# Four-layer hybrid forward pass: differential attention, pooling, SSM, sliding-window and forgetting attention

A Trainium2 kernel in Tile, and a series of changes to it. Each change is traced through the code, then its result is given.

The kernel keeps 512 tokens of width 1024 as eight feature tiles of `[P, S]` and runs two `layer1` layers, then two `layer2` layers that sum three gated branches in `mg`. Weights arrive as pieces of at most two K tiles: `wload` loads `raw` into one of three `wr` slots, ScalarE writes `H`, VectorE writes the remainder `L`, and TensorE forms three products per K tile in PSUM. Each norm sums squares in `acc`, and `finish_norm` turns them into the column factors `rc` and the broadcast tile `rB`. In `layer2`, `mix` runs the gates three chunks ahead of `project`, which multiplies the branch tiles `y` by rows of `w_proj_2`. The scheduler derives the waits from accesses to tiles, and a slot passes on only when all accessors of its earlier tile are done.

## The inputs

The reference program's inputs, by name, type and shape:

~~~text
x: float32 [1, 512, 1024]
norm1_g: float32 [2, 1024]
w_in: float32 [2, 1024, 6144]
q_norm_g: float32 [2, 128]
k_norm_g: float32 [2, 128]
lam_q1: float32 [2, 128]
lam_k1: float32 [2, 128]
lam_q2: float32 [2, 128]
lam_k2: float32 [2, 128]
subln_g: float32 [2, 256]
pool_w: float32 [2, 4, 256, 256]
pool_scale: float32 [2, 1024]
w_out: float32 [2, 1024, 1024]
norm2_g: float32 [2, 1024]
w_ffn_in: float32 [2, 1024, 5632]
w_ffn_out: float32 [2, 2816, 1024]
norm_w_2: float32 [2, 1024]
w_in_2: float32 [2, 1024, 12832]
conv_w_2: float32 [2, 4, 2048]
conv_b_2: float32 [2, 2048]
dt_bias_2: float32 [2, 16]
a_log_2: float32 [2, 16]
d_skip_2: float32 [2, 16]
ssm_norm_w_2: float32 [2, 1024]
sinks_2: float32 [2, 16]
f_bias_2: float32 [2, 16]
gate_bias_2: float32 [2, 3, 1024]
w_proj_2: float32 [2, 3, 1024, 1024]
w_out_2: float32 [2, 1024, 1024]
final_norm_w_2: float32 [1024]
~~~

## The kernel

This version passes the check below. Parts that the changes do not touch are left out, as marked.

~~~python
import math
from contextlib import ExitStack
import numpy as np
import concourse.bass as bass
import concourse.tile as tile
from concourse import mybir
F32 = mybir.dt.float32
F32R = mybir.dt.float32r
BF16 = mybir.dt.bfloat16
AF = mybir.ActivationFunctionType
ALU = mybir.AluOpType
AX = mybir.AxisListType.X
P = 128
S = 512
D = 1024
KT = D // P
TT = S // P
WK = 2
NG = 6
NA = 4
NT = 2
NSA = 3
EPS = 1e-6
NEG = -1e30
HID = 2816
FFN_GROUPS = ((0, 8), (8, 8), (16, 6))
def const_arrays():
# ... lines 28 to 30 left out
    def tables(theta, rot):
        inv = (f(theta) ** (-np.arange(0, rot, 2, dtype=f) / f(rot))).astype(f)
        ang = (tok[:, :, None] * inv[None, None, :]).astype(f)
        return np.cos(ang).astype(f), np.sin(ang).astype(f)
    c1, s1 = tables(500000.0, 32)
    c2, s2 = (np.tile(t.transpose(2, 1, 0).reshape(32, S), (4, 1)) for t in tables(10000.0, 64))
# ... lines 37 to 43 left out
    parts = [
        ("ident", np.eye(P)),
        ("triones", np.concatenate([(ar[:, None] <= ar[None, :]) * 1.0, np.ones((P, S - P))], 1)),
        ("strict", (ar[:, None] > ar[None, :]) * 1.0),
        ("chunk", np.concatenate([np.zeros((P, S - P)), chunk], 1)),
        ("band", np.concatenate([prev, causal], 1)),
# ... lines 50 to 57 left out
def offsets(parts):
    off, o = {}, 0
    for n, w in parts:
        off[n] = (o, w)
        o += w
    return off, o
CONST_COLS = [("ident", P), ("triones", S), ("oneh", 16), ("band", 2 * P),
              ("strict", P), ("c1", 64), ("s1", 64), ("inv", 16), ("chunk", S),
              ("c2", S), ("s2", S)]
CONST_OFF, CONST_N = offsets(CONST_COLS)
CONST_KEEP = CONST_OFF["strict"][0]
CONST_BLK1 = CONST_OFF["c1"][0]
CONST_SWA = CONST_OFF["c2"][0]
COL_COLS = [("n1", 16), ("n2", 16), ("nw", 16), ("fin", 8), ("pscale", 16), ("cw", 128), ("cb", 32),
            ("gb", 48), ("qg", 2), ("kg", 2), ("sub", 4), ("ssm", 16), ("lam", 8)]
COL_OFF, COL_N = offsets(COL_COLS)
ROW_COLS = [("qg", 64), ("kg", 64), ("dtf", 64), ("alog", 32), ("dskip", 32), ("sinks", 32)]
ROW_OFF, ROW_N = offsets(ROW_COLS)
def col_arrays(a):
    def cols(v):
        return v.reshape(-1, P).T
    qg, kg = a["q_norm_g"], a["k_norm_g"]
    one = np.ones((2, 32), np.float32)
    parts = {
        "n1": cols(a["norm1_g"]), "n2": cols(a["norm2_g"]), "nw": cols(a["norm_w_2"]),
        "fin": cols(a["final_norm_w_2"]), "pscale": cols(a["pool_scale"]),
        "cw": cols(a["conv_w_2"]), "cb": cols(a["conv_b_2"]), "gb": cols(a["gate_bias_2"]),
        "qg": np.concatenate([one, qg[:, 32:]], 1).T, "kg": np.concatenate([one, kg[:, 32:]], 1).T,
# ... lines 86 to 89 left out
def row_arrays(a):
    parts = {
        "qg": a["q_norm_g"][:, :32], "kg": a["k_norm_g"][:, :32],
        "dtf": np.concatenate([a["dt_bias_2"], a["f_bias_2"]], 1),
        "alog": a["a_log_2"], "dskip": a["d_skip_2"], "sinks": a["sinks_2"],
    }
    row = np.concatenate([parts[n].reshape(-1) for n, _ in ROW_COLS])
    return np.ascontiguousarray(np.broadcast_to(row, (P, ROW_N)))
SZ = (2048, 1024, 16, 1024, 256, 256, 1024, 1024, 1024, 1024, 16, 1024, 3072)
XBC, ZA, DT, BQ, BK, BV, BZ, CQ, CK, CV, CF, CZ, GT = (int(v) for v in np.cumsum((0,) + SZ)[:-1])
# ... lines 100 to 113 left out
W_TOTAL = 2 * (1024 * 6144 + 4 * 256 * 256 + 1024 * 1024 + 1024 * 5632 + 2816 * 1024
               + 1024 * (12832 + 96) + 3 * 1024 * 1024 + 1024 * 1024)
class Kernel:
    def __init__(self, tc, x, wts, consts, colsd, rowsd, out):
        self.tc, self.nc = tc, tc.nc
        self.x_d, self.w_d, self.c_d, self.col_d, self.row_d, self.out_d = x, wts, consts, colsd, rowsd, out
        self.plan, self.woff = [], 0
    def tt(self, out, a, b, op, eng=None):
        (eng or self.nc.vector).tensor_tensor(out, a, b, op=op)
    def mul(self, out, a, b, eng=None):
        self.tt(out, a, b, ALU.mult, eng)
    def add(self, out, a, b, eng=None):
        self.tt(out, a, b, ALU.add, eng)
    def sub(self, out, a, b, eng=None):
        self.tt(out, a, b, ALU.subtract, eng)
    def ts(self, out, a, s1, op0, s2=None, op1=None, eng=None):
        e = eng or self.nc.vector
        if s2 is None:
            e.tensor_scalar(out, a, s1, None, op0=op0)
        else:
            e.tensor_scalar(out, a, s1, s2, op0=op0, op1=op1)
    def stt(self, out, a, s, b, op0, op1):
        self.nc.vector.scalar_tensor_tensor(out, a, s, b, op0=op0, op1=op1)
    def masked(self, out, nm, sc, mask, scale, init=3e38):
        self.nc.vector.tensor_tensor_reduce(out=out, in0=sc, in1=mask, scale=-scale, scalar=init,
                                            op0=ALU.add, op1=ALU.min, accum_out=nm)
    def act(self, out, a, f, **kw):
        self.nc.scalar.activation(out, a, f, **kw)
    def mm(self, out, l, r, start, stop):
        self.nc.tensor.matmul(out, l, r, start=start, stop=stop)
    def mm3(self, out, l, r, start, stop):
        self.mm(out, l[0], r[0], start, False)
        self.mm(out, l[0], r[1], False, False)
        self.mm(out, l[1], r[0], False, stop)
    def pair(self, pool, shape, tag, bufs=1):
        return [pool.tile(shape, F32R, tag=tag + n, name=tag + n, bufs=bufs) for n in "HL"]
    def split_v(self, pool, pss, n, tag):
        v = self.pair(pool, [P, TT, n], "v")
        for i, ps in enumerate(pss):
            t = pool.tile([P, 2, n], F32, tag=tag, name="vt")
            self.mul(t, ps, self.rc[:, 2 * i:2 * i + 2].unsqueeze(2).to_broadcast([P, 2, n]))
            self.split_to(*(x[:, 2 * i:2 * i + 2] for x in v), t)
        return v
    def tr(self, out, a):
        self.nc.tensor.transpose(out, a, self.ident)
    def rpow(self, out, a):
        n = a.shape[-1]
        self.tt(out, a, self.mhalf[:, :n], ALU.pow, self.nc.gpsimd)
    def col(self, name, i):
        o, _ = COL_OFF[name]
        return self.cols[:, o + i:o + i + 1]
    def row(self, name, i, n):
        o, _ = ROW_OFF[name]
        return self.rows[:, o + i * n:o + (i + 1) * n]
    def cst(self, name):
        o, n = CONST_OFF[name]
        if o >= CONST_BLK1:
            return self.consts1[:, o - CONST_BLK1:o - CONST_BLK1 + n]
        return self.consts[:, o:o + n]
    def split(self, src, scale=None):
        H = self.act_p.tile([P, S], F32R, tag="act", name="aH")
        L = self.act_p.tile([P, S], F32R, tag="act", name="aL")
        self.split_to(H, L, src, scale)
        return H, L
    def split_to(self, H, L, src, scale=None):
        if scale is None:
            self.act(H, src, AF.Copy)
            self.sub(L, src, H.bitcast(F32))
        else:
            self.act(H, src, AF.Copy, scale=scale)
            self.stt(L, src, scale, H.bitcast(F32), ALU.mult, ALU.subtract)
    def wload(self, name, idx, rows, nr, ranges, width):
        n = P * nr * width
# ... lines 187 to 189 left out
        raw = self.wr_p.tile([P, WK, 256], F32, tag="wr", name="wr")
        H = self.wh_p.tile([P, WK, 256], F32R, tag="wH", name="wH")
        L = self.wl_p.tile([P, WK, 256], F32R, tag="wL", name="wL")
        raw, H, L = (t[:, :nr, :width] for t in (raw, H, L))
        self.nc.sync.dma_start(raw, src)
        self.act(H, raw, AF.Copy)
        self.sub(L, raw, H.bitcast(F32))
        return H, L
    def halves(self, name, idx, r0, nk, ranges, width=256):
        k0 = 0
        while k0 < nk:
            n = min(WK, nk - k0)
            if callable(r0):
                rows = [seg for k in range(k0, k0 + n) for seg in r0(k)]
            else:
                rows = [(r0 + k0 * P, n * P)]
            yield k0, n, self.wload(name, idx, rows, n, ranges, width)
            k0 += n
    def proj_b(self, name, idx, ranges, acts, width=256, r0=0, late=0):
        nk = len(acts)
        w = list(self.halves(name, idx, r0, nk, ranges, width))
        out = [self.ps_mm.tile([P, S], F32, tag="mm", name="mmb") for _ in range(width // P)]
        for lo, hi in ((0, nk - late), (nk - late, nk)):
            for j, ps in enumerate(out):
                sl = slice(j * P, (j + 1) * P)
                for k0, n, (H, L) in w:
                    for k in range(n):
                        kk = k0 + k
                        if lo <= kk < hi:
                            xH, xL = acts[kk]
                            self.mm(ps, H[:, k, sl], xH, kk == 0, False)
                            self.mm(ps, H[:, k, sl], xL, False, False)
                            self.mm(ps, L[:, k, sl], xH, False, kk == nk - 1)
        return out
    def proj_a(self, name, idx, ranges, acts):
# ... lines 225 to 228 left out
        for i in range(2):
            ps = self.ps_mm.tile([P, 2, 256], F32, tag="mm", name="mma")
            for k0, n, (H, L) in w:
                for k in range(n):
                    xH, xL = acts[k0 + k]
                    kk = k0 + k
                    for t in range(2):
                        sl = slice((2 * i + t) * P, (2 * i + t + 1) * P)
                        self.mm(ps[:, t], xH[:, sl], H[:, k, :], kk == 0 and t == 0, False)
                        self.mm(ps[:, t], xL[:, sl], H[:, k, :], False, False)
                        self.mm(ps[:, t], xH[:, sl], L[:, k, :], False, kk == nk - 1 and t == 1)
            out.append(ps)
        return out
    def begin_norm(self, gname, layer, quick=False):
        self.quick = quick
        self.norm = (gname, layer)
        self.xg = []
        self.acc = self.nrm_p.tile([P, S], F32, tag="acc", name="acc")
    def finish_x(self, k, x, need_split=True, store=False):
        gname, layer = self.norm
        if store:
            self.nc.sync.dma_start(self.xs_d[k], x)
        if need_split:
            self.xg.append(self.split(x, self.col(gname, layer * KT + k)))
        if k == 0:
            self.act(self.acc, x, AF.Square)
        else:
            sq = self.nrm_p.tile([P, S], F32, tag="sq", name="sq")
            self.act(sq, x, AF.Square)
            self.add(self.acc, self.acc, sq, None if self.quick else self.nc.gpsimd)
        if k == KT - 1:
            self.finish_norm()
    def finish_norm(self):
        ps = self.ps_tp.tile([P, S], F32, tag="tp", name="ssq")
        for t in range(TT):
            self.mm(ps[:, t:t + 1], self.acc[:, t * P:(t + 1) * P], self.ones[:, :1], True, True)
        ms = self.nrm_p.tile([P, TT], F32, tag="ms", name="ms")
        self.ts(ms, ps[:, :TT], 1.0 / D, ALU.mult, EPS, ALU.add)
        self.rc = self.nrm_p.tile([P, TT], F32, tag="rc", name="rc", bufs=2)
        self.rpow(self.rc, ms)
        self.rh = self.nrm_p.tile([P, TT], F32, tag="rh", name="rh", bufs=2)
        self.ts(self.rh, self.rc, 0.5, ALU.mult)
        dg = self.nrm_p.tile([P, TT, P], F32, tag="sq", name="dg")
        self.mul(dg, self.ident.unsqueeze(1).to_broadcast([P, TT, P]),
                 self.rc.unsqueeze(2).to_broadcast([P, TT, P]))
        pb = self.ps_tp.tile([P, S], F32, tag="tp", name="rB_ps")
        self.mm(pb, self.ones, dg.rearrange("p t c -> p (t c)"), True, True)
        self.rB = self.nrm_p.tile([P, S], F32, tag="rB", name="rB", bufs=2)
        self.act(self.rB, pb, AF.Copy)
    def setup(self, ctx):
        tc, nc = self.tc, self.nc
        pool = lambda n, b, **kw: ctx.enter_context(tc.tile_pool(name=n, bufs=b, **kw))
        cp = pool("const", 1)
        self.cp = cp
        self.act_p = pool("actp", 33)
        self.wr_p, self.wh_p, self.wl_p = pool("wrp", 3), pool("whp", 6), pool("wlp", 6)
        self.nrm_p = pool("nrm", 1)
        self.ps_mm = pool("psmm", 3, space=bass.MemoryType.PSUM)
        self.ps_sc = pool("pssc", 2, space=bass.MemoryType.PSUM)
        self.ps_tp = pool("pstp", 3, space=bass.MemoryType.PSUM)
        self.xs_d = nc.dram_tensor("x_mid", (KT, P, S), F32, kind="Internal").ap()
        self.cols = cp.tile([P, COL_N], F32, name="cols")
        n1 = COL_OFF["n1"][1]
        nc.sync.dma_start(self.cols[:, :n1], self.col_d[:, :n1])
        self.ones = cp.tile([P, P], F32, name="ones")
        nc.vector.memset(self.ones, 1.0)
        self.act(self.ones, self.ones, AF.Copy)
    def setup2(self, wp):
        tc, nc, cp = self.tc, self.nc, self.cp
        n1 = COL_OFF["n1"][1]
        nc.sync.dma_start(self.cols[:, n1:], self.col_d[:, n1:])
        o, n = COL_OFF["pscale"]
        self.ts(self.cols[:, o:o + n], self.cols[:, o:o + n], 0.5, ALU.mult)
        self.consts1 = wp.tile([P, CONST_SWA - CONST_BLK1], F32, name="consts1")
        nc.sync.dma_start(self.consts1, self.c_d[:, CONST_BLK1:CONST_SWA])
        self.consts = cp.tile([P, CONST_KEEP], F32, name="consts")
        nc.sync.dma_start(self.consts, self.c_d[:, :CONST_KEEP])
        self.rows = cp.tile([P, ROW_N], F32, name="rows")
        nc.sync.dma_start(self.rows, self.row_d)
        self.ident = self.cst("ident")
        self.mhalf = cp.tile([P, 16], F32, name="mhalf")
        nc.vector.memset(self.mhalf, -0.5)
        self.identb = cp.tile([P, P], BF16, name="identb")
        nc.vector.tensor_copy(self.identb, self.ident)
        self.causal = cp.tile([P, P], BF16, name="causal")
        self.strict = cp.tile([P, P], F32R, name="strictr")
        self.oneh = cp.tile([64, 16], F32R, name="onehr")
        strict = self.wr_p.tile([P, WK, 256], F32, tag="wr", name="strict")[:, 0, :P]
        nc.sync.dma_start(strict, self.c_d[:, CONST_KEEP:CONST_BLK1])
        nc.vector.tensor_copy(self.causal, self.cst("band")[:, P:])
        nc.scalar.activation(self.strict, strict, AF.Copy)
        nc.scalar.activation(self.oneh, self.cst("oneh")[:64], AF.Copy)
        o, n = COL_OFF["cw"]
        n2 = n + COL_OFF["cb"][1] + COL_OFF["gb"][1]
        self.ts(self.cols[:, o:o + n2], self.cols[:, o:o + n2], 0.5, ALU.mult)
        for l in range(2):
            o = COL_OFF["sub"][0] + 2 * l
            lam_init = 0.8 - 0.6 * math.exp(-0.3 * l)
            self.ts(self.cols[:, o:o + 2], self.cols[:, o:o + 2], 0.5 * (1.0 - lam_init), ALU.mult)
    def layer1(self, l, wp):
# ... lines 329 to 332 left out
        pr = wp.tile([P, 2], F32, tag="lpr", name="lpr")
        self.mul(pr, self.cols[:, lo:lo + 4:2], self.cols[:, lo + 1:lo + 4:2])
        pl = self.ps_tp.tile([P, S], F32, tag="tp", name="lam_ps")
        self.mm(pl[:, :2], self.ones, pr, True, True)
        el = wp.tile([P, 2], F32, tag="lel", name="lel")
        self.act(el, pl[:, :2], AF.Exp)
        self.nlam = wp.tile([P, 1], F32, tag="nlam", name="nlam")
        self.ts(self.nlam, el[:, 1:2], el[:, 0:1], ALU.subtract, -lam_init, ALU.add)
        self.rot = {}
        for q in ("qg", "kg"):
            g = self.row(q, l, 32)
            A = wp.tile([P, TT, 2, 16], F32, tag="rA" + q, name="rA")
            B = wp.tile([P, TT, 2, 16], F32, tag="rB" + q, name="rBt")
            gb = g.rearrange("p (u c) -> p u c", u=2)
            for u in range(2):
# ... lines 348 to 350 left out
                s = self.cst("s1").rearrange("p (t c) -> p t c", t=TT)
                self.mul(A[:, :, u], c, gu, nc.gpsimd)
                self.mul(B[:, :, u], s, go, nc.gpsimd)
            self.ts(B[:, :, 0], B[:, :, 0], -1.0, ALU.mult, eng=nc.gpsimd)
            self.rot[q] = (A, B)
        r2 = wp.tile([P, TT], F32, tag="r2", name="r2")
# ... lines 357 to 373 left out
        hn = self.xg
        rB = self.rB
        for gi, (h0, nh) in enumerate(FFN_GROUPS):
            last = gi == len(FFN_GROUPS) - 1
            hid = []
            for i in range(nh):
                c = (h0 + i) * P
                pg, pu = self.proj_b("w_ffn_in", l, [(c, P), (HID + c, P)], hn)
                t = wp.tile([P, S], F32, tag="g", name="ff_t", bufs=2)
                u = wp.tile([P, S], F32, tag="p0", name="ff_u", bufs=2)
                th = wp.tile([P, S], F32, tag="p1", name="ff_th", bufs=2)
                self.mul(t, pg, rB)
                self.act(th, t, AF.Tanh, scale=0.5)
                self.mul(u, pu, rB)
                self.stt(t, th, 1.0, t, ALU.add, ALU.mult)
                self.stt(u, u, 0.5, t, ALU.mult, ALU.mult)
                hid.append(self.split(u))
            if last:
                self.begin_norm(*(("n1", 1) if l == 0 else ("nw", 0)))
            for c in range(4):
                for j, ps in enumerate(self.proj_b("w_ffn_out", l, [(c * 256, 256)], hid, r0=h0 * P)):
# ... lines 395 to 398 left out
    def qk1(self, l, h, which):
        wp, nc = self.wp, self.nc
        base = 1024 if which == "qg" else 2048
        ps = self.proj_a("w_in", l, [(base + h * 256, 256)], self.xg)
        ss = wp.tile([P, TT, 2], F32, tag="qss", name="qss", bufs=2)
        for i in range(2):
            sq = wp.tile([P, 4, P], F32, tag="qsq", name="qsq")
# ... lines 406 to 408 left out
        rq = wp.tile([P, TT, 2], F32, tag="rq", name="rq", bufs=2)
# ... lines 410 to 413 left out
        qn = wp.tile([P, TT, 2, P], F32, tag="qn", name="qn")
# ... lines 415 to 419 left out
        A, B = self.rot[which]
        m = wp.tile([P, TT, 2, 32], F32, tag="rm", name="rm")
        n = wp.tile([P, TT, 2, 32], F32, tag="rn", name="rn")
# ... lines 423 to 428 left out
        for c in range(2):
            pt = self.ps_tp.tile([P, S], F32, tag="tp", name="qT_ps")
# ... lines 431 to 436 left out
    def attn1(self, l, h):
# ... lines 438 to 443 left out
        on = wp.tile([P, TT, 256], F32, tag="on", name="on")
        for i in range(TT):
            N = (i + 1) * P
            mx = wp.tile([P, 2], F32, tag="mx", name="mx", bufs=3)
            sm = wp.tile([P, 2], F32, tag="sm", name="sm", bufs=3)
            pt = []
            for c in range(2):
                sc = self.ps_sc.tile([P, S], F32, tag="sc", name="sc")
                self.mm3(sc[:, :N], [t[:, i * P:N] for t in q[c]], [t[:, :N] for t in k[c]], True, True)
                p = wp.tile([P, S], F32, tag=f"p{c}", name="p", bufs=2)
# ... lines 454 to 460 left out
            tp = self.ps_tp.tile([P, S], F32, tag="tp", name="aT_ps")
# ... lines 462 to 465 left out
            av = self.ps_tp.tile([P, S], F32, tag="tp", name="av")
            for j in range(i + 1):
                self.mm3(av[:, :256], [t[:, j * P:(j + 1) * P] for t in aT], [t[:, j] for t in v], j == 0, j == i)
            ss = wp.tile([P, 2], F32, tag="oss", name="oss", bufs=2)
            jk = wp.tile([P, 256], F32, tag="ojk", name="ojk")
            self.act(jk, av[:, :256], AF.Square, accum_out=ss[:, 0:1])
            self.ts(ss[:, 0:1], ss[:, 0:1], 1.0 / 256, ALU.mult, EPS, ALU.add)
            self.rpow(ss[:, 1:2], ss[:, 0:1])
            self.act(on[:, i], av[:, :256], AF.Copy, scale=ss[:, 1:2])
        Ts = []
        for j in range(2):
            tp = self.ps_tp.tile([P, S], F32, tag="tp", name="oT_ps")
            for t in range(TT):
                self.tr(tp[:, t * P:(t + 1) * P], on[:, t, j * P:(j + 1) * P])
            T = wp.tile([P, S], F32, tag=f"Ts{j}", name="Ts", bufs=2)
            self.act(T, tp, AF.Copy, scale=self.col("sub", 2 * l + j))
            Ts.append(T)
        return Ts
    def merge1(self, l, h, Ts):
        wp, nc = self.wp, self.nc
        rB = self.rB
        w = 2 << h
        pooled = []
        for j, ps in enumerate(self.proj_b("w_in", l, [(h * 256, 256)], self.xg)):
            u = wp.tile([P, 16 + S], F32, tag="u", name="u", bufs=2)
            nc.gpsimd.memset(u[:, :16], 0.0)
            self.mul(u[:, 16:], ps, rB)
            src = u
            sh = 1
            while sh < w:
                o = wp.tile([P, 16 + S], F32, tag="ws", name="ws", bufs=2)
                lo = 2 * sh - 1
                self.add(o[:, lo:], src[:, lo:], src[:, lo - sh:16 + S - sh], nc.gpsimd)
                src = o
                sh *= 2
            pl = wp.tile([P, S], F32, tag="g", name="pl", bufs=2)
            self.stt(pl, src[:, 16:], 1.0 / w, u[:, 16:], ALU.mult, ALU.subtract)
            self.mul(src[:, 16:16 + w], src[:, 16:16 + w], self.cst("inv")[:, :w], nc.gpsimd)
            self.sub(pl[:, :w], src[:, 16:16 + w], u[:, 16:16 + w], nc.gpsimd)
            pooled.append(self.split(pl))
        Ps = []
        for j, ps in enumerate(self.proj_b("pool_w", (l, h), [(0, 256)], pooled)):
            o = wp.tile([P, S], F32, tag=f"Ps{j}", name="Ps")
            self.act(o, ps, AF.Copy, scale=self.col("pscale", l * KT + 2 * h + j))
            Ps.append(o)
        merged = []
        for base, dst in ((4096, Ps), (5120, Ts)):
            for j, ps in enumerate(self.proj_b("w_in", l, [(base + h * 256, 256)], self.xg)):
                g = wp.tile([P, S], F32, tag="g", name="g", bufs=2)
                self.mul(g, ps, rB)
                self.act(g, g, AF.Tanh, scale=0.5)
                self.stt(dst[j], g, 1.0, dst[j], ALU.add, ALU.mult)
        for j in range(2):
            self.add(Ps[j], Ps[j], Ts[j], nc.gpsimd)
            merged.append(self.split(Ps[j]))
        return merged
    def layer2(self, l, bp):
        tc = self.tc
        self.mg = bp.tile([P, KT, S], F32, tag="mg", name="mg")
        with tc.tile_pool(name=f"br0_{l}", bufs=1) as wp:
            self.wp = wp
            y = self.branch_ssm(l, bp)
        with tc.tile_pool(name=f"gate_{l}", bufs=NG) as gp:
            self.mix(l, 0, y, gp)
            for i, branch in ((1, self.branch_swa), (2, self.branch_fox)):
                with tc.tile_pool(name=f"br{i}_{l}", bufs=1) as wp:
# ... lines 532 to 535 left out
    def mix(self, l, i, y, gp):
        gate = {}
        ahead = NG // 2
        for c in range(4 + ahead):
            if c < 4:
                gate[c] = ([gp.tile([P, S], F32, tag="G", name="G") for _ in range(2)] if i else
                           [self.mg[:, 2 * c], self.mg[:, 2 * c + 1]])
                self.gates(l, i, c, gate[c])
            if c >= ahead:
                self.project(l, i, c - ahead, y, gate[c - ahead])
    def out2(self, l, gp):
        merged = []
        for n in range(KT):
            merged.append(self.split(self.mg[:, n], 0.5))
        self.begin_norm(*(("nw", 1) if l == 0 else ("fin", 0)), quick=l == 1)
        xs = []
        for c in range(4):
            for j, ps in enumerate(self.proj_b("w_out_2", l, [(c * 256, 256)], merged)):
                n = 2 * c + j
                if l == 0:
                    x = gp.tile([P, S], F32, tag="G", name="x")
                else:
                    x = self.act_p.tile([P, S], F32, tag="act", name="x")
                self.nc.sync.dma_start(x, self.xs_d[n])
                xs.append(x)
                self.add(x, ps, x)
                self.finish_x(n, x, need_split=l == 0, store=l == 0)
        return xs
    def branch_ssm(self, l, bp):
        self.steps2(l, bp)
        return [t for g in range(4) for t in self.mamba(l, g)]
    def branch_swa(self, l, bp):
        self.nsink = self.wp.tile([P, 32], F32, tag="nsink", name="nsink")
        o, n = ROW_OFF["sinks"]
        self.ts(self.nsink, self.rows[:, o:o + n], -1.0, ALU.mult)
        self.rope_tables()
        self.swa_kv(l)
        return [t for pr in range(2) for t in self.swa(l, pr)]
    def branch_fox(self, l, bp):
        self.fox_cum(l)
        return [t for g in range(4) for t in self.fox(l, g)]
    def gates(self, l, i, c, dst):
        for j, ps in enumerate(self.proj_b("w_in_2", l, [(GT + i * D + c * 256, 256)], self.xg)):
            self.mul(dst[j], ps, self.rB)
            self.act(dst[j], dst[j], AF.Tanh, scale=0.5, bias=self.col("gb", (l * 3 + i) * KT + 2 * c + j))
    def project(self, l, i, c, y, gate):
        r0 = 0
        if i == 1:
            r0 = lambda k: [((k // 4 * 8 + k % 4) * 64, 64), ((k // 4 * 8 + 4 + k % 4) * 64, 64)]
        for j, ps in enumerate(self.proj_b("w_proj_2", (l, i), [(c * 256, 256)], y, r0=r0)):
            n = 2 * c + j
            self.stt(gate[j], gate[j], 1.0, ps, ALU.add, ALU.mult)
            if i:
                self.add(self.mg[:, n], self.mg[:, n], gate[j], self.nc.gpsimd)
    def steps2(self, l, bp):
        wp, nc = self.wp, self.nc
        ps, = self.proj_b("w_in_2", l, [(DT, 16), (CF, 16)], self.xg, width=P)
        raw = wp.tile([P, S], F32, tag="xs", name="raw", bufs=2)[:32]
        self.mul(raw, ps[:32], self.rB[:32])
        tp = self.ps_tp.tile([P, S], F32, tag="tp", name="dt_ps")
        for t in range(TT):
            nc.tensor.transpose(tp[:, t * 32:(t + 1) * 32], raw[:, t * P:(t + 1) * P], self.ident[:32, :32])
        x = wp.tile([P, TT, 32], F32, tag="dtx", name="dtx")
        self.add(x, tp[:, :128].rearrange("p (t h) -> p t h", t=TT),
                 self.row("dtf", l, 32).unsqueeze(1).to_broadcast([P, TT, 32]))
        u = wp.tile([P, TT, 32], F32, tag="dtu", name="dtu")
        z = wp.tile([P, TT, 32], F32, tag="dtz", name="dtz")
        w = wp.tile([P, TT, 32], F32, tag="dtw", name="dtw")
        self.act(u, x, AF.Abs)
        self.act(u, u, AF.Exp, scale=-1.0)
        self.ts(z, u, 2.0, ALU.add)
        nc.vector.reciprocal(z, z)
        self.mul(z, z, u)
        self.mul(w, z, z)
        self.ts(u, w, 1.0 / 19, ALU.mult)
        for n in (17, 15, 13, 11, 9, 7, 5, 3):
            self.stt(u, u, 1.0 / n, w, ALU.add, ALU.mult)
        self.stt(u, u, 1.0, z, ALU.add, ALU.mult)
        dt = wp.tile([P, TT, 16], F32, tag="dt", name="dt")
        self.ts(dt, x[:, :, :16], 0.0, ALU.max)
        self.stt(dt, u[:, :, :16], 2.0, dt, ALU.mult, ALU.add)
        lf = bp.tile([P, TT, 64], F32, tag="lf", name="lf")
        nc.gpsimd.memset(lf, 0.0)
        self.ts(lf[:, :, :16], x[:, :, 16:], 0.0, ALU.min)
        self.stt(lf[:, :, :16], u[:, :, 16:], -2.0, lf[:, :, :16], ALU.mult, ALU.add)
        nc.vector.tensor_copy(lf[:, :, 32:48], lf[:, :, :16])
        a = wp.tile([P, 16], F32, tag="sa", name="sa")
        self.act(a, self.row("alog", l, 16), AF.Exp)
        ad = wp.tile([P, TT, 16], F32, tag="ad", name="ad")
        self.stt(ad, dt, -1.0, a.unsqueeze(1).to_broadcast([P, TT, 16]), ALU.mult, ALU.mult)
        aH = wp.tile([P, TT, 16], F32R, tag="aH", name="adH")
        aL = wp.tile([P, TT, 16], F32R, tag="aL", name="adL")
        self.split_to(aH, aL, ad)
        tp = self.ps_tp.tile([P, S], F32, tag="tp", name="ecum_ps")
        adf = ad.rearrange("p t h -> p (t h)")
        self.mm(tp[:, :64], self.cst("triones")[:, :P], adf, True, True)
        self.mm(tp[:, 64:128], self.ones, adf, True, True)
        ec = wp.tile([P, 2, TT, 16], F32, tag="ec", name="ec")
        self.act(ec.rearrange("p u t h -> p (u t h)"), tp[:, :128], AF.Exp)
        self.dt, self.aH, self.aL, self.ecum, self.dec, self.lf = dt, aH, aL, ec[:, 0], ec[:, 1], lf
    def conv(self, l, ps, ti, out):
        wp, nc = self.wp, self.nc
        u = wp.tile([P, 4 + S], F32, tag="cu", name="cu", bufs=2)
        nc.gpsimd.memset(u[:, :4], 0.0)
        self.mul(u[:, 4:], ps, self.rB)
        a = wp.tile([P, S], F32, tag="ca", name="ca", bufs=2)
        cw = lambda j: self.col("cw", (l * 4 + j) * 16 + ti)
        self.act(a, u[:, 4:], AF.Identity, scale=cw(3), bias=self.col("cb", l * 16 + ti))
        for j in range(3):
            self.stt(a, u[:, 1 + j:1 + j + S], cw(j), a, ALU.mult, ALU.add)
        self.act(out, a, AF.Tanh)
        self.stt(out, out, 1.0, a, ALU.add, ALU.mult)
    def mamba(self, l, g):
        wp, nc = self.wp, self.nc
# ... lines 650 to 652 left out
        xdt = wp.tile([P, TT, 256], F32, tag="xdt", name="xdt", bufs=2)
        y = wp.tile([P, TT, 256], F32, tag="y", name="y", bufs=2)
        pss = self.proj_b("w_in_2", l, [(XBC + g * 256, 256)], self.xg)
        dsk = self.row("dskip", l, 16)
        for j, ps in enumerate(pss):
            xs = wp.tile([P, S], F32, tag="xs", name="xs", bufs=2)
            self.conv(l, ps, 2 * g + j, xs)
            tp = self.ps_tp.tile([P, S], F32, tag="tp", name="xs_ps")
            for t in range(TT):
                self.tr(tp[:, t * P:(t + 1) * P], xs[:, t * P:(t + 1) * P])
            h = h0 + 2 * j
            src = tp.rearrange("p (t h d) -> p t h d", t=TT, h=2)
# ... lines 665 to 670 left out
        bmT = wp.tile([P, S], F32, tag="bmT", name="bmT", bufs=2)
        cmT = wp.tile([P, S], F32, tag="cmT", name="cmT", bufs=2)
        self.conv(l, pss[0], 8 + g, bmT)
        self.conv(l, pss[1], 12 + g, cmT)
        tp = self.ps_tp.tile([P, S], F32, tag="tp", name="bm_ps")
        for t in range(TT):
            self.tr(tp[:, t * P:(t + 1) * P], bmT[:, t * P:(t + 1) * P])
        bm = wp.tile([P, TT, P], F32, tag="bm", name="bm", bufs=2)
        self.act(bm.rearrange("p t n -> p (t n)"), tp, AF.Copy)
        z = wp.tile([P, TT, 256], F32, tag="z", name="z", bufs=2)
        for i, ps in enumerate(self.proj_a("w_in_2", l, [(ZA + g * 256, 256)], self.xg)):
# ... lines 682 to 686 left out
        ss = wp.tile([P, TT, 2], F32, tag="gss", name="gss", bufs=2)
        prev = None
        for c in range(TT):
            cs = slice(c * P, (c + 1) * P)
            Ms = []
            for nm, src in (("MH", self.aH), ("ML", self.aL)):
                M = wp.tile([P, 4, P], F32R, tag=nm, name=nm)
                self.mul(M, tri4, src[:, c, h0:h0 + 4].bitcast(F32).unsqueeze(2).to_broadcast([P, 4, P]), nc.gpsimd)
                Ms.append(M)
            seg = self.ps_sc.tile([P, S], F32, tag="sc", name="seg")
            for i, M in enumerate(Ms):
                self.mm(seg, self.strict, M.rearrange("p h l -> p (h l)"), i == 0, i == 1)
            E = wp.tile([P, 4, P], F32, tag="E", name="E", bufs=2)
            self.act(E.rearrange("p h l -> p (h l)"), seg, AF.Exp)
            cb = self.ps_tp.tile([P, S], F32, tag="tp", name="cb")
            self.mm(cb[:, :P], bmT[:, cs], cmT[:, cs], True, True)
            cbm = wp.tile([P, P], F32, tag="cbm", name="cbm", bufs=2)
            self.mul(cbm, cb[:, :P], tri)
            G = wp.tile([P, 4, P], F32, tag="G", name="G", bufs=2)
            self.mul(G, E, cbm.unsqueeze(1).to_broadcast([P, 4, P]))
            yp = self.ps_sc.tile([P, S], F32, tag="sc", name="yp")
            for h in range(4):
                self.mm(yp[:, h * 64:(h + 1) * 64], G[:, h], xdt[:, c, h * 64:(h + 1) * 64], True, True)
            if c:
                self.mm(yp[:, 256:], cmT[:, cs], prev, True, True)
                yo = wp.tile([P, 256], F32, tag="yo", name="yo", bufs=2)
# ... lines 713 to 715 left out
            if c < TT - 1:
                xw = wp.tile([P, 256], F32, tag="xw", name="xw")
                self.mul(xw.rearrange("p (h d) -> p h d", h=4), xdt[:, c].rearrange("p (h d) -> p h d", h=4),
                         E[:, :, P - 1:P].to_broadcast([P, 4, 64]), nc.gpsimd)
                st = self.ps_tp.tile([P, S], F32, tag="tp", name="st")
                self.mm(st[:, :256], bm[:, c], xw, True, True)
                new = wp.tile([P, 256], F32, tag="prev", name="prev", bufs=2)
# ... lines 723 to 731 left out
            jk = wp.tile([P, 256], F32, tag="yo", name="jk", bufs=2)
# ... lines 733 to 737 left out
        for j in range(2):
            tp = self.ps_tp.tile([P, S], F32, tag="tp", name="yT_ps")
# ... lines 740 to 743 left out
    def rope_tables(self):
        self.rope = []
        for n in ("c2", "s2"):
            t = self.wp.tile([P, S], F32, tag="r" + n, name="r" + n)
            o, w = CONST_OFF[n]
            self.nc.sync.dma_start(t, self.c_d[:, o:o + w])
            self.mul(t, t, self.rB, self.nc.gpsimd)
            self.rope.append(t)
    def rope_split(self, pss):
# ... lines 753 to 755 left out
        for a, b, op in ((0, 1, ALU.subtract), (1, 0, ALU.add)):
            m = wp.tile([P, S], F32, tag="m", name="m")
            n = wp.tile([P, S], F32, tag="n", name="n")
# ... lines 759 to 765 left out
    def gather(self, dst, row, parts, part, h):
        for k in range(2):
            self.nc.sync.dma_start(dst[row + 32 * k:row + 32 * k + 32].bitcast(F32),
                                   parts[k][part][32 * h:32 * h + 32].bitcast(F32))
    def swa_kv(self, l):
# ... lines 771 to 773 left out
        self.kH = [wp.tile([P, S], F32R, tag=f"kH{i}", name="kH") for i in range(4)]
        self.kL = [wp.tile([P, S], F32R, tag=f"kL{i}", name="kL") for i in range(2)]
# ... lines 776 to 779 left out
        self.v = wp.tile([P, TT, 256], F32, tag="v", name="v")
# ... lines 781 to 783 left out
    def swa(self, l, pr):
        wp, nc = self.wp, self.nc
        out = []
        for jp in range(2):
# ... lines 788 to 791 left out
            A = [wp.tile([P, 2, S], F32R, tag="A", name="A", bufs=NSA) for _ in range(2)]
# ... lines 793 to 799 left out
            ts_ = [wp.tile([P, S], F32, tag=f"t{j}", name="t") for j in range(2)]
            for i in range(TT):
                N = P if i == 0 else 256
# ... lines 803 to 805 left out
                for kv in range(2):
                    h0 = 8 * pr + 4 * kv + 2 * jp
                    sc = self.ps_sc.tile([P, 2, 256], F32, tag="sc", name="sc")
# ... lines 809 to 814 left out
                    st = wp.tile([P, 3, 2], F32, tag="st", name="st", bufs=4)
                    nm, es, sm = (st[:, k] for k in range(3))
                    sk = self.row("sinks", l, 16)[:, h0:h0 + 2]
                    p = wp.tile([P, 2, 256], F32, tag="p", name="p", bufs=3)
# ... lines 819 to 830 left out
                    tp = self.ps_tp.tile([P, 2, 2, P], F32, tag="tp", name="pT_ps")
# ... lines 832 to 834 left out
                    t = wp.tile([P, 2, 2, P], F32, tag="pT", name="pT", bufs=2)
                    self.act(t[:, :nb], tp[:, :nb], AF.Copy)
                    pT.append(t)
                av = self.ps_tp.tile([P, 2, P], F32, tag="tp", name="av")
# ... lines 839 to 848 left out
    def silu_b(self, ps, j, tag="th"):
        wp = self.wp
        zr = wp.tile([P, S], F32, tag=f"w{j}", name="zr", bufs=2)
        th = wp.tile([P, S], F32, tag=tag, name="th")
        self.mul(zr, ps, self.rB)
        self.act(th, zr, AF.Tanh, scale=0.5)
        self.stt(zr, th, 1.0, zr, ALU.add, ALU.mult)
        return zr
    def fox_cum(self, l):
        wp, nc = self.wp, self.nc
        ps = self.ps_tp.tile([64, S], F32, tag="tp", name="cum_ps")
        tri = self.cst("triones")
        for t in range(TT):
            self.mm(ps[:, t * P:], self.lf[:, t], tri[:, :S - t * P], t == 0, t == TT - 1)
        hl = wp.tile([64, S], F32R, tag="cumHL", name="cumHL")
        tmp = wp.tile([64, S], F32R, tag="th", name="cumH")
        self.act(tmp, ps, AF.Copy)
        self.act(hl[:32], ps[:32], AF.Copy)
        self.sub(hl[32:], ps[32:], tmp[32:].bitcast(F32))
        self.cum = hl
    def fox_qk(self, l, c):
        wp, nc = self.wp, self.nc
        A, B1 = [], []
        for which, ps in zip("qk", self.proj_b("w_in_2", l, [(CQ + c, P), (CK + c, P)], self.xg)):
            t = wp.tile([P, S], F32, tag="t", name="qk")
            tH = wp.tile([P, S], F32R, tag="tH", name="qkH")
            if which == "q":
                tL = wp.tile([P, S], F32R, tag="tL", name="qL")
            else:
                tL = wp.tile([P, S], F32R, tag="B2", name="kL", bufs=2)
            self.mul(t, ps, self.rB)
            self.split_to(tH, tL, t)
            for h in range(2):
                hs = slice(64 * h, 64 * h + 64)
                os = slice(64 - 64 * h, 128 - 64 * h)
                tag, other, dst = ("A", tL, A) if which == "q" else ("B1", tH, B1)
                d = wp.tile([P, S], F32R, tag=tag, name=tag, bufs=NA)
                nc.sync.dma_start(d[hs].bitcast(F32), tH[hs].bitcast(F32))
                nc.sync.dma_start(d[os].bitcast(F32), other[hs].bitcast(F32))
                dst.append(d)
        return A, B1, tL
    def fox(self, l, g):
        wp, nc = self.wp, self.nc
        c0 = g * 256
        v = wp.tile([P, TT, 256], F32, tag="v", name="v")
# ... lines 894 to 898 left out
        for j in range(2):
            A, B1, kL = self.fox_qk(l, c0 + j * P)
            CB = []
            for h in range(2):
                hd = 4 * g + 2 * j + h
                cb = self.ps_tp.tile([P, S], F32, tag="tp", name="cumB_ps")
                self.mm(cb, self.oneh[:, hd:hd + 1].to_broadcast([64, P]), self.cum, True, True)
                CB.append(wp.tile([P, S], F32, tag="CB", name="CB", bufs=2))
                self.act(CB[h], cb, AF.Copy)
            y = wp.tile([P, S], F32, tag=f"y{j}", name="y")
            for i in range(TT):
                N = (i + 1) * P
                pTs = []
                for h in range(2):
                    sc = self.ps_sc.tile([P, S], F32, tag="sc", name="sc")
# ... lines 914 to 918 left out
                    st = wp.tile([P, 3], F32, tag="st", name="st", bufs=4)
                    p = wp.tile([P, S], F32, tag="p", name="p", bufs=3)
                    self.masked(p[:, :N], st[:, 0:1], sc[:, :N], CB[h][:, :N], 0.125)
                    self.act(p[:, :N], p[:, :N], AF.Exp, bias=st[:, 0:1], scale=-1.0, accum_out=st[:, 1:2])
                    nc.vector.reciprocal(st[:, 2:3], st[:, 1:2])
                    self.ts(p[:, :N], p[:, :N], st[:, 2:3], ALU.mult)
                    tp = self.ps_tp.tile([P, S], F32, tag="tp", name="pT_ps")
                    for b in range(i + 1):
                        self.tr(tp[:, b * P:(b + 1) * P], p[:, b * P:(b + 1) * P])
                    pT = wp.tile([P, S], F32, tag="pT", name="pT", bufs=NT)
                    self.act(pT[:, :N], tp[:, :N], AF.Copy)
                    pTs.append(pT)
                av = self.ps_tp.tile([P, P], F32, tag="tp", name="av")
# ... lines 932 to 936 left out
                o = slice(i * P, N)
                self.stt(y[:, o], av, 0.5, ws[j][:, o], ALU.mult, ALU.mult)
            out.append(self.split(y))
        return out
def body(tc, x, wts, consts, colsd, rowsd, out, stop=None):
    k = Kernel(tc, x, wts, consts, colsd, rowsd, out)
    with ExitStack() as ctx:
        k.setup(ctx)
        with tc.tile_pool(name="blk1", bufs=1) as wp:
            k.xT = wp.tile([P, KT, S], F32, name="xT")
# ... lines 947 to 949 left out
            for i in range(KT):
                tc.nc.sync.dma_start(k.xT[:, i], x[:, i])
                if i in (0, 2, 4):
                    k.early.append(next(first))
            k.setup2(wp)
            for i in range(KT):
                k.finish_x(i, k.xT[:, i])
                if i == 1:
                    k.early.append(next(first))
            for l in range(2):
                k.layer1(l, wp)
                if stop == l + 1:
                    for i in range(KT):
                        tc.nc.sync.dma_start(out[:, i], k.xT[:, i])
                    return k
        with tc.tile_pool(name="blk2", bufs=1) as bp:
            for l in range(2):
                xs = k.layer2(l, bp)
                if stop == l + 3:
                    for i in range(KT):
                        tc.nc.sync.dma_start(out[:, i], k.xs_d[i] if l == 0 else xs[i])
                    return k
            for i in range(KT):
                k.stt(xs[i], xs[i], k.col("fin", i), k.rB, ALU.mult, ALU.mult)
                tc.nc.sync.dma_start(out[:, i], xs[i])
    return k
def arrays_of(inputs):
    a = {n: np.asarray(v, dtype=np.float32) for n, v in inputs.items()}
    c = const_arrays()
    x = np.ascontiguousarray(a["x"][0].T.reshape(KT, P, S).transpose(1, 0, 2))
    cst = np.ascontiguousarray(np.concatenate([c[n] for n, _ in CONST_COLS], 1))
    return a, {"xt": x, "consts": cst, "cols": col_arrays(a), "rows": row_arrays(a)}
def kernel(**inputs):
# ... lines 983 to 986 left out
    dram = {n: nc.dram_tensor(n, v.shape, F32, kind="ExternalInput").ap() for n, v in arrays.items()}
    wts = nc.dram_tensor("wts", (W_TOTAL,), F32, kind="ExternalInput").ap()
    out = nc.dram_tensor("out", (P, KT, S), F32, kind="ExternalOutput").ap()
# ... lines 990 to 996 left out
~~~

## The check

Each version is built for the chip and then run in the instruction-level simulator with its race detector on. The run must end, and the outputs must be finite and agree with the reference within bounds. A version can fail by a data race (a PSUM bank conflict among them), a semaphore race, a deadlock, NaN or inf, wrong values, a read of memory that it has not written, or a refusal by the build. The simulator fills memory that was never written with NaN and refuses most reads of bytes that still belong to an earlier tile. Tile gives a tile its slot at its first write; tiles of one tag take their slots in the order in which the code first writes them, while other ready work may be reordered; a deadlock over slots is found when the kernel is built.

## Change 1, to the kernel above

~~~diff
--- before.py
+++ after.py
@@ -19,6 +19,7 @@
 NG = 6
 NA = 4
 NT = 2
+FIN_POOL = (1, 4, 6)
 NSA = 3
 EPS = 1e-6
 NEG = -1e30
@@ -275,6 +276,7 @@
         self.mm(pb, self.ones, dg.rearrange("p t c -> p (t c)"), True, True)
         self.rB = self.nrm_p.tile([P, S], F32, tag="rB", name="rB", bufs=2)
         self.act(self.rB, pb, AF.Copy)
+        self.rB_ps = pb
     def setup(self, ctx):
         tc, nc = self.tc, self.nc
         pool = lambda n, b, **kw: ctx.enter_context(tc.tile_pool(name=n, bufs=b, **kw))
@@ -560,6 +562,8 @@
                 xs.append(x)
                 self.add(x, ps, x)
                 self.finish_x(n, x, need_split=l == 0, store=l == 0)
+                if l and n in FIN_POOL:
+                    self.act(x, x, AF.Copy, scale=self.col("fin", n))
         return xs
     def branch_ssm(self, l, bp):
         self.steps2(l, bp)
@@ -580,7 +584,7 @@
             self.act(dst[j], dst[j], AF.Tanh, scale=0.5, bias=self.col("gb", (l * 3 + i) * KT + 2 * c + j))
     def project(self, l, i, c, y, gate):
         r0 = 0
-        if i == 1:
+        if i in (0, 2, 4):
             r0 = lambda k: [((k // 4 * 8 + k % 4) * 64, 64), ((k // 4 * 8 + 4 + k % 4) * 64, 64)]
         for j, ps in enumerate(self.proj_b("w_proj_2", (l, i), [(c * 256, 256)], y, r0=r0)):
             n = 2 * c + j
@@ -970,7 +974,10 @@
                         tc.nc.sync.dma_start(out[:, i], k.xs_d[i] if l == 0 else xs[i])
                     return k
             for i in range(KT):
-                k.stt(xs[i], xs[i], k.col("fin", i), k.rB, ALU.mult, ALU.mult)
+                if i in FIN_POOL:
+                    k.mul(xs[i], xs[i], k.rB, tc.nc.gpsimd)
+                else:
+                    k.stt(xs[i], xs[i], k.col("fin", i), k.rB_ps, ALU.mult, ALU.mult)
                 tc.nc.sync.dma_start(out[:, i], xs[i])
     return k
 def arrays_of(inputs):
~~~

The change scales three final tiles on ScalarE and multiplies them by `rB` on GpSimd, has the other five read `rB_ps` from PSUM, and switches the condition in `project` that selects the permuted rows. Two things are to be checked: whether `pb` keeps its `tp` slot until the last read of `rB_ps`, and whether each branch's row order in `project` matches the order of its `y` tiles.

`pb` is a `tp` tile of `self.ps_tp`, which has three slots and stays open until `body` leaves its `ExitStack`. The last `finish_norm` runs inside `finish_x` for `n` = 7 of `out2` with `l` = 1. After it, the final loop in `body` writes no `tp` tile, so nothing claims the slot before the five `stt` reads. Each `stt` takes one tensor from PSUM, and the GpSimd multiplies read only `xs[i]` and `k.rB`, both in SBUF. This place holds.

`mix` calls `project` with `i` = 0, 1 and 2. In `fox`, `hd = 4 * g + 2 * j + h`, so output tile k holds heads 2k and 2k+1. With `i in (0, 2, 4)`, branch 2 gets for k = 1 the rows of heads 1 and 5, while its tile holds heads 2 and 3. `mamba` tiles 0 and 1 come from the first 256 channels, heads 0 to 3, and meet rows of heads 0, 4, 1, 5.

Branch 1 loses the permutation: `swa` with `pr` = `jp` = 0 has `h0` 0 and 4, so heads 0, 1, 4, 5 meet rows of heads 0 to 3. Every row is still used once, so the results are finite, but `mg` and the output are wrong.

Verdict: it gives wrong values.

Result: the version gave wrong values.

~~~text
output 0 (1, 512, 1024): relative error 1.099e+00 (under 2e-2 is asked for); farthest at (0, 62, 397): 3.721423864364624 for -1.741455316543579
~~~

## Change 2, to the kernel above

~~~diff
--- before.py
+++ after.py
@@ -314,7 +314,7 @@
         self.strict = cp.tile([P, P], F32R, name="strictr")
         self.oneh = cp.tile([64, 16], F32R, name="onehr")
         strict = self.wr_p.tile([P, WK, 256], F32, tag="wr", name="strict")[:, 0, :P]
-        nc.sync.dma_start(strict, self.c_d[:, CONST_KEEP:CONST_BLK1])
+        nc.scalar.dma_start(strict, self.c_d[:, CONST_KEEP:CONST_BLK1])
         nc.vector.tensor_copy(self.causal, self.cst("band")[:, P:])
         nc.scalar.activation(self.strict, strict, AF.Copy)
         nc.scalar.activation(self.oneh, self.cst("oneh")[:64], AF.Copy)
~~~

The change issues the load of the `strict` staging tile from the ScalarE queue instead of the SyncE queue. Two things are to be checked: whether the ScalarE copy into `self.strict` waits until that load has fully landed, and whether the load's wait for a free `wr` slot depends on no instruction queued behind it on ScalarE.

The load writes `strict`, the `[:, 0, :P]` slice of a `wr` tile, with the 128 columns `CONST_KEEP:CONST_BLK1`. `nc.scalar.activation(self.strict, strict, AF.Copy)` reads the same slice. The dependency is recorded on the tile, so the copy waits on the load's semaphore although both stand on ScalarE. The Trainium skill, page "DMA: Bandwidth & Descriptors", lets ScalarE issue plain copies and states that the full count of 16 means all data has landed. The copy therefore reads complete data.

`wr` has three slots, and the pieces taken at `i` = 0, 2 and 4 fill them before `setup2`. The `strict` tile is the fourth and takes the first piece's slot. That slot is released by `self.act(H, raw, AF.Copy)` on ScalarE and `self.sub(L, raw, H.bitcast(F32))` on VectorE.

By data, the first needs only its own SyncE load, and the second needs that load and the first. `wH` and `wL` have six slots for three pieces, so neither waits for a slot. The new load can be placed only after that ScalarE copy, and nothing queued behind it feeds either accessor, so its wait ends.

Verdict: it passes the check.

Result: the version passed the check.

## Change 3, on top of change 2

~~~diff
--- before.py
+++ after.py
@@ -949,12 +949,12 @@
             k.early = []
             for i in range(KT):
                 tc.nc.sync.dma_start(k.xT[:, i], x[:, i])
-                if i in (0, 2, 4):
+                if i == 1:
                     k.early.append(next(first))
             k.setup2(wp)
             for i in range(KT):
                 k.finish_x(i, k.xT[:, i])
-                if i == 1:
+                if i % 2 and i > 1:
                     k.early.append(next(first))
             for l in range(2):
                 k.layer1(l, wp)
~~~

The change takes one early weight piece from `first` during the `xT` loads instead of three, and three during the `finish_x` loop instead of one. Two things are to be checked: whether `k.early` still holds the same pieces in the same order when its consumer reads them, and whether the `wr`, `wH` and `wL` slots can be granted in the new first-write order without a circular wait.

`halves` is a generator that yields its pieces in ascending `k0`, so `next(first)` gives the same sequence wherever it is called. The version it starts from takes three pieces in the load loop and one in the `finish_x` loop. The new conditions take one at `i` = 1, then three at `i` = 3, 5 and 7. Both give four appends, all before `k.layer1`. Between them `setup2` and `finish_x` call no `wload`, so the order in which weights are requested is unchanged too.

First writes of `wr` now run piece 0, `strict`, piece 1, piece 2, piece 3 over three slots. The first three need no release. Pieces 2 and 3 need released slots; piece 0's is released once that piece's `H` copy and `L` subtract are done. The slot of `strict` is released once `nc.scalar.activation(self.strict, strict, AF.Copy)` has read it.

Each of these accessors needs a load, and the subtract also the `H` copy, all written earlier in the code. Four pieces use four of the six `wH` and `wL` slots, and eight splits use 16 of the 33 `act` slots. No release depends on a later piece, so no circle forms.

Verdict: it passes the check.

Result: the version passed the check.

## Change 4, to the kernel above

This one passes the check and is taken as given; later changes start from it.

~~~diff
--- before.py
+++ after.py
@@ -19,6 +19,7 @@
 NG = 6
 NA = 4
 NT = 2
+FIN_POOL = (1, 4, 6)
 NSA = 3
 EPS = 1e-6
 NEG = -1e30
~~~

## Change 5, on top of change 4

~~~diff
--- before.py
+++ after.py
@@ -276,6 +276,7 @@
         self.mm(pb, self.ones, dg.rearrange("p t c -> p (t c)"), True, True)
         self.rB = self.nrm_p.tile([P, S], F32, tag="rB", name="rB", bufs=2)
         self.act(self.rB, pb, AF.Copy)
+        self.rB_ps = pb
     def setup(self, ctx):
         tc, nc = self.tc, self.nc
         pool = lambda n, b, **kw: ctx.enter_context(tc.tile_pool(name=n, bufs=b, **kw))
@@ -561,6 +562,8 @@
                 xs.append(x)
                 self.add(x, ps, x)
                 self.finish_x(n, x, need_split=l == 0, store=l == 0)
+                if l and n in FIN_POOL:
+                    self.act(x, x, AF.Copy, scale=self.col("fin", n))
         return xs
     def branch_ssm(self, l, bp):
         self.steps2(l, bp)
@@ -581,7 +584,7 @@
             self.act(dst[j], dst[j], AF.Tanh, scale=0.5, bias=self.col("gb", (l * 3 + i) * KT + 2 * c + j))
     def project(self, l, i, c, y, gate):
         r0 = 0
-        if i == 1:
+        if i in (0, 2, 4):
             r0 = lambda k: [((k // 4 * 8 + k % 4) * 64, 64), ((k // 4 * 8 + 4 + k % 4) * 64, 64)]
         for j, ps in enumerate(self.proj_b("w_proj_2", (l, i), [(c * 256, 256)], y, r0=r0)):
             n = 2 * c + j
~~~

The change stores `pb` as `self.rB_ps`, scales the final `x` tiles listed in `FIN_POOL` by the `fin` column inside `out2`, and switches the condition in `project` that selects the permuted rows. Two things are to be checked: whether each tile of `xs` is multiplied by its `fin` column exactly once before the store, and whether each branch's `w_proj_2` rows match the order of its `y` tiles.

`out2` with `l` = 1 now runs `self.act(x, x, AF.Copy, scale=self.col("fin", n))` on tiles 1, 4 and 6. The final loop in `body` is untouched and applies `k.stt(xs[i], xs[i], k.col("fin", i), k.rB, ALU.mult, ALU.mult)` to all eight tiles. Three tiles, 384 of the 1024 features, therefore carry the `fin` column twice, which is wrong wherever a weight is neither 0 nor 1. `self.rB_ps` gains no reader and adds no access.

`project` is called with `i` = 0, 1 and 2. In `fox`, `hd = 4 * g + 2 * j + h` puts heads 2k and 2k+1 in tile k, yet branch 2 now takes permuted rows: tile 1 holds heads 2 and 3 and meets the rows of heads 1 and 5. Branch 0 is permuted likewise. Branch 1 takes plain rows, although `swa` at `pr` = `jp` = 0 covers heads 0, 1, 4 and 5 and the first 256 rows belong to heads 0 to 3.

This second fault is met first, because `mix` of the first `layer2` layer runs long before the last scaling. Through `mg` and `w_out_2` it reaches every output feature, with finite but wrong values.

Verdict: it gives wrong values.

Result: the version gave wrong values.

~~~text
output 0 (1, 512, 1024): relative error 1.103e+00 (under 2e-2 is asked for); farthest at (0, 222, 234): 2.851806879043579 for -2.6916770935058594
~~~
